# A change to a kernel

A Trainium2 kernel in raw Bass. Each change is traced through the code before it is run; then its result is given, and at the end why.

## The inputs

From the reference program:

~~~python
D_MODEL = 1024
BATCH = 1
SEQ = 256
DEPTH = 2
HEAD_DIM = 64
RET_HEADS = (3 * D_MODEL // 8) // HEAD_DIM
MOBA_HEADS = (3 * D_MODEL // 8) // HEAD_DIM
CONV_GROUPS = (D_MODEL // 4) // HEAD_DIM
RET_WIDTH = RET_HEADS * HEAD_DIM
MOBA_WIDTH = MOBA_HEADS * HEAD_DIM
CONV_WIDTH = CONV_GROUPS * HEAD_DIM
MIX_WIDTH = RET_WIDTH + MOBA_WIDTH + CONV_WIDTH
IN_WIDTH = 4 * RET_WIDTH + 3 * MOBA_WIDTH + 2 * CONV_WIDTH
D_FF = ((8 * D_MODEL // 3 + 255) // 256) * 256
RET_CHUNK = 256
RET_ROT_BASE = 10000.0
MOBA_BLOCK = 256
MOBA_TOPK = 3
MOBA_QBLOCK = 128
ROPE_THETA = 500000.0
ROPE_DIMS = HEAD_DIM // 4
CONV_KERNEL = 31
FFN_RES_WEIGHT = 0.5
EPS = 1e-6
PAD_MULT = 256
ROPE_DIM = HEAD_DIM // 4
Q_BLOCK = 128
NEG_INF = -1e30
RMS_EPS = 1e-6
NSA_HEADS = 4
NSA_CMP_LEN = 32
NSA_CMP_STRIDE = 16
NSA_CMP_HIDDEN = 128
NSA_SEL_LEN = 64
NSA_SEL_TOPK = 16
NSA_WINDOW = 512
NSA_FORCE_SCORE = 1e4
DIL_PATTERNS = ((128, 1), (512, 4), (2048, 16))
DIL_HEADS_PER_GROUP = 2
def setup_inputs(seed=0):
    out = dict(first_inputs(seed))
    for name, value in second_inputs(seed + 1).items():
        if name != "x":
            out[name + "_2"] = value
    return out
def setup_inputs(seed=0):
    import zlib
    import numpy as np
    out = dict(_drawn_inputs(seed))
    spreads = {}
    factors = {'ffn1_norm': 3.795,
     'conv_b': 2.842,
     'conv_ln_g': 5.642,
     'conv_ln_b': 6.081,
     'ffn2_norm': 5.314,
     'final_norm': 2.775,
     'norm_g_2': 3.057,
     'nsa_cmp_pe_2': 7.726}
    for name, (base, spread) in spreads.items():
        noise = np.random.default_rng([zlib.crc32(name.encode()), seed]).standard_normal(out[name].shape)
        drawn = base * np.exp(spread * noise) if base else spread * noise
        out[name] = jnp.asarray(drawn.astype(out[name].dtype))
    for name, factor in factors.items():
        out[name] = (out[name] * factor).astype(out[name].dtype)
    return out
~~~

## The kernel

This version passes the check below. Parts that the changes do not touch are left out, as marked.

~~~python
import concourse.bass as bass
from concourse import mybir
import numpy as np
from contextlib import ExitStack
F32 = mybir.dt.float32
F32R = mybir.dt.float32r
I32 = mybir.dt.int32
ALU = mybir.AluOpType
ACT = mybir.ActivationFunctionType
AX = mybir.AxisListType
P = 128
D = 1024
FF = 2816
# ... lines 14 to 20 stand in the diff
    for name, n in CONST_PARTS:
        out[name] = (at, n)
        at += n
    return out, at
def constants():
    cols, n = const_cols()
    c = np.zeros((P, n), np.float32)
    def put(name, a):
        o, w = cols[name]
        c[:, o:o + w] = np.asarray(a, np.float32).reshape(P, w)
    i = np.arange(P)[:, None]
    j = np.arange(P)[None, :]
    put("ident", np.eye(P))
    put("ones", np.ones((P, P)))
    m = np.zeros((P, 3, 2, P))
    for g, dil in enumerate((1, 4, 16)):
        off = (j >= i) if g == 0 else ((i - j) % dil == 0)
# ... lines 38 to 43 stand in the diff
    f = np.float32
    lg = np.log1p(-np.exp2(f(-5.0) - np.arange(6, dtype=np.float32))).astype(np.float32)
    dec = np.zeros((P, 6, 2 * P), np.float32)
# ... lines 47 to 86 left out
class Weights:
    def __init__(self, A):
        self.A, self.units, self.ada_at = A, [], 0
        ada = [0] * 5 + ADA_BY
        for si, kind in enumerate(SUBS):
# ... lines 92 to 97 left out
            elif kind in ("F1", "F2"):
                b = int(kind[1]) - 1
                W = A["ffn_w_in_2"][l, b]
# ... lines 101 to 112 left out
    def gemm(self, label, W, K, c0, w):
        nk = 4 if w > 256 else 8
        for k0 in range(0, K, nk):
            n = min(nk, K - k0)
            self.units.append(dict(kind="w", label=label, nk=n, w=w, per=2 if w > 256 else 4,
                                   src=[(wview(W, k0, n, c0, w), 0, w)]))
    def ada(self, upto, a, b):
        n = upto - self.ada_at
        for m in range(n):
# ... lines 122 to 124 left out
            W = self.A["ada_w_2"][l]
            self.units.insert(a + (b - a) * (2 * m + 1) // (2 * n) + m, dict(
                kind="a", label=None, nk=4, w=512, q=q, half=half,
                src=[(wview(W, 4 * half, 4, (6 * j + i) * 512, 512), 0, 512)]))
# ... lines 129 to 140 left out
    def mix1(self, l):
        A = self.A
        for n in ORDER1:
            self.gemm(n, A["w_in"][l], 8, *L1CH[n])
        W = A["w_out"][l]
# ... lines 146 to 149 left out
    def mix2(self, l, ada):
        A = self.A
        W = A["mix_w_in_2"][l]
# ... lines 153 to 161 left out
        for k0 in (0, 4):
            for h in range(2):
                self.units.append(dict(kind="w", label="wo2", nk=4, w=512, per=2,
                                       src=[(wview(A["mix_w_out_2"][l], k0, 4, 512 * h, 512), 0, 512)]))
        self.ada(ada, len(self.units) - 20, len(self.units) - 8)
class Memory:
    def __init__(self, nc, ctx):
        self.nc, self.top, self.end = nc, (nc.sbuf_base + 63) // 64 * 64, 0
        cols, NC = const_cols()
        self.cst = self.sb("cst", [P, NC])
        def C(name):
# ... lines 173 to 179 stand in the diff
        self.sin2 = C("sin2").rearrange("p (t f) -> p t f", t=2)
        self.cmpm = C("cmpm").rearrange("p (t n) -> p t n", t=2)
        self.cmp01 = C("cmp01").rearrange("p (t n) -> p t n", t=2)
        sb, at = self.sb, self.at
# ... lines 184 to 222 left out
        self.pt = [sb(f"pt{i}", [P, 768]) for i in range(2)]
        self.ptT = [sb(f"ptT{i}", [P, 768]) for i in range(2)]
        self.ym = sb("ym", [P, 2, D])
        self.small = sb("small", [P, 256])
# ... lines 227 to 231 left out
        self.qk = {n: sb("T" + n, [P, 3, S]) for n in ("rq", "rk")}
# ... lines 233 to 237 left out
        self.mv = sb("mv", [P, 2, 384])
# ... lines 239 to 245 left out
        self.qn = sb("qn", [P, 2, S])
        self.kd = sb("kd", [P, 4, S])
        self.vn = sb("vn", [P, 2, 2, 64])
        self.vd = sb("vd", [P, 2, 384])
        self.vf = sb("vf", [P, 2, 384])
        self.ng = sb("ng", [P, 2, 12])
# ... lines 252 to 263 left out
        ps = [ctx.enter_context(nc.psum_tensor(f"ps{i}", [P, 512], F32))[:, :] for i in range(4)]
        self.s45 = ctx.enter_context(nc.psum_tensor("s45", [P, 1024], F32))
        ps += [self.s45[:, 0:512], self.s45[:, 512:1024]]
        ps += [ctx.enter_context(nc.psum_tensor(f"ps{i}", [P, 512], F32))[:, :] for i in range(6, 8)]
        self.ps = ps
    def at(self, name, shape, dt, at):
        return self.nc.alloc_sbuf_tensor_at(name, shape, dt, offset=at)
    def sb(self, name, shape, dt=F32):
# ... lines 272 to 280 left out
        self.handle, self.engine, self.n, self.at = handle, engine, 0, {}
class Landed:
    def __init__(self, handle):
        self.handle, self.engine, self.n = handle, None, 0
class Signals:
    def __init__(self, sem):
        self.sub, self.turned, self.prod = (Sem(sem(n), "PE") for n in ("s_sub", "s_turned", "s_prod"))
        self.hi, self.act = (Sem(sem(n), "ACT") for n in ("s_hi", "s_act"))
        self.lo, self.vec = (Sem(sem(n), "DVE") for n in ("s_lo", "s_vec"))
        self.pow = Sem(sem("s_pow"), "POOL")
        self.raw = [Landed(sem(f"s_raw{i}")) for i in range(NR)]
        self.bias = [Landed(sem(f"s_bias{i}")) for i in range(2)]
        self.x = [Landed(sem(f"s_x{i}")) for i in range(2)]
        self.cst0, self.cst, self.rows1, self.rows2, self.misc, self.foxb, self.gain, self.out = (
            Landed(sem(n)) for n in ("s_cst0", "s_cst", "s_rows1", "s_rows2", "s_misc", "s_foxb", "s_gain", "s_out"))
# ... lines 296 to 301 left out
class Order:
    engine = None
# ... lines 304 to 308 left out
        self.free = [None] * 8
# ... lines 310 to 315 left out
        self.pt_free, self.ptT_free, self.zt_free = [None, None], [None, None], [None, None]
# ... lines 317 to 321 left out
    def new(self, sem, name):
        self.ids[name] = self.ids.get(name, 0) + 1
        return sem, (name, self.ids[name])
    def wait_ge(self, *events):
        for ev in events:
            if ev is None or self.count:
                continue
            sem, key = ev
            if sem.engine is None:
                value, at, who = key, key, sem
            else:
                (value, at), who = sem.at[key], sem.engine
            if self.seen.get(who, 0) < at:
                self.e.wait_ge(sem.handle, value)
                self.seen[who] = at
    def then_inc(self, ins, event):
        sem, key = event
        ins.then_inc(sem.handle, 1)
        self.place += 1
        if self.count:
            assert key not in sem.at, key
            sem.n += 1
            sem.at[key] = (sem.n, self.place)
# ... lines 345 to 402 left out
        done = (self.s.act if i >= 4 else self.s.vec, ("ada", q))
        self.sum_mod(q, b)
        self.keep_mod(q, s, i, b, done)
        self.free[b] = (self.s.vec, ("modsum", q)) if i in (2, 3) else done
# ... lines 407 to 438 left out
        done = self.new(self.s.act, "sq")
# ... lines 440 to 444 left out
        done = self.new(self.s.pow, "rr")
# ... lines 446 to 462 left out
        for n, (k, b, tk) in enumerate(p):
# ... lines 464 to 477 left out
        for n, (k, b, tk) in enumerate(p):
# ... lines 479 to 501 left out
        self.free[b] = (self.s.vec, ("scaled", s, 7))
# ... lines 503 to 542 left out
        done = self.new(self.s.vec, "x")
# ... lines 544 to 546 left out
        self.free[b] = self.xr[t, h] = done
    def add_part(self, t, h, b, tok, ga, done):
        pass
    def into_x(self, label, banks2, X, K, ready, ga, nx, hook, start=None, td=None):
        turned, p = nx is None, None
        for h in range(2):
# ... lines 553 to 561 left out
            if h == 0:
                b0 = b
# ... lines 564 to 636 left out
    def gate(self, t, b, w, tg, rs, done):
        pass
# ... lines 639 to 663 left out
    def scores(self, st):
        n = self.nstep
        self.nstep += 1
        st.i = n % 2
        if st.wide:
            st.base, st.bb = 0, (4, 5)
# ... lines 670 to 685 stand in the diff
        st.blocks = []
        for sgm in st.segs:
            o = sgm["o"]
            for pi, (q, k, w) in enumerate(sgm["parts"]):
                for kb in range(w // P):
                    st.blocks.append((sgm, o, pi, kb))
                    o += P
        st.turned = {}
# ... lines 694 to 700 left out
        self.pt_free[st.i] = tk
    def turn_part(self, st, r0, n, tk, tc):
# ... lines 703 to 721 stand in the diff
    def job(self, label, done):
        self.jobs.append(dict(label=label, k=0, b=None, done=done))
# ... lines 724 to 738 left out
    def turn_y(self, k, after, pos, dst):
        b = self.next_t()
        tk, th, tl = self.new(self.s.turned, "y"), self.new(self.s.act, "y"), self.new(self.s.vec, "y")
        self.y_part(k, after, pos, dst, b, tk, th, tl)
        self.free[b] = tl
        self.y_turned = tk
# ... lines 745 to 761 stand in the diff
        self.rotate_part(z, cos, sin, n, half, after, done)
        self.rt_free = done
# ... lines 764 to 766 left out
    def heads_in(self, b, tk, zi, rot, rs):
        z = self.m.zt[zi]
        for t in range(2):
            r = self.new(self.s.act, "zin")
            self.rows_part(z[:, t, 0:384], b[t], 384, tk, rs, t, ACT.Copy, self.zt_free[zi], r)
            self.free[b[t]] = r
        if rot is not None:
# ... lines 774 to 782 stand in the diff
        for t in range(2):
            r = self.new(self.s.act, "rows")
            self.rows_part(dst[:, t, 0:w], b[t], w, tk, rs, t, f, None, r)
# ... lines 786 to 789 left out
    def mix1(self, l, nx):
        m, s = self.m, self.s
        rdy = {}
# ... lines 793 to 816 left out
        def q_done(n, zi, rot):
            def done(b, tk):
                r = self.heads_in(b, tk, zi, rot, True)
                def post():
                    rdy[n] = self.heads_out(m.qk[n], zi, r)
                self.posts.append((self.taken, post))
            return done
        def v_done(n, dst, f=ACT.Copy):
# ... lines 825 to 830 left out
        done = {"c": c_done, "mv": v_done("mv", m.mv), "rv": v_done("rv", m.rv), "rg": v_done("rg", m.rg, ACT.Silu)}
        zi = 0
        for n in ORDER1:
            if n not in done:
                done[n] = q_done(n, zi, rope if n[0] == "m" else ret)
                zi = 1 - zi
# ... lines 837 to 844 left out
        steps = []
        for h in range(6):
            lo = 64 * (h % 2)
# ... lines 848 to 854 stand in the diff
        tok = conv["tok"]
        normed = (s.act, ("normed", l))
# ... lines 857 to 882 left out
        for h in range(8):
            if h < 6:
                n = self.nstep
                self.nstep += 1
                b, at = 4 + n % 2, h % 4
# ... lines 888 to 891 left out
            if h > 1:
                hh = h - 2
                at, d, t2 = heads[hh]
# ... lines 895 to 919 left out
        self.pt_free = [tk, tk]
# ... lines 921 to 942 left out
    def mix2(self, l, a, nx):
        m, s = self.m, self.s
        rdy, kdr = {}, {}
        cst = (s.cst, 16)
# ... lines 947 to 957 left out
        def n1_done(b, tk):
# ... lines 959 to 967 left out
            def post():
                rdy["qn"], tkq = self.turn_heads(lambda i, t: z[:, t, i * P:(i + 1) * P], 2, m.qn, [rdy["ro"]])
                self.zt_free[0] = tkq
                for j in range(4):
                    b = self.next_t()
                    tk, kdr[j] = self.new(s.turned, "kd"), self.new(s.act, "kd")
                    self.turn_kd(l, j, b, tk, kdr[j])
                    self.free[b] = kdr[j]
# ... lines 976 to 986 stand in the diff
            rdy["dv"] = self.rows_out(m.vd, b, tk, 384, False)
        def fv_done(b, tk):
# ... lines 989 to 1012 left out
        self.job("n0", n0_done)
        self.job("n1", n1_done)
        self.job("dq", q_done("dq", 0, rope2))
        self.job("dk", q_done("dk", 1, rope2))
# ... lines 1017 to 1023 stand in the diff
            self.job("mg", mg_done(i))
        while "qn" not in rdy:
            self.fill()
        self.cmp_blocks(l, kdr)
# ... lines 1028 to 1036 left out
        self.free[b] = (s.act, ("hidT", l))
# ... lines 1038 to 1040 left out
        self.free[b] = (s.vec, ("vbd", l, 3))
# ... lines 1042 to 1049 left out
        self.pt_free[0] = (s.turned, ("cmpp", l))
        self.free[6] = (s.act, ("cmppT", l))
        self.fill()
# ... lines 1053 to 1059 stand in the diff
                lo = 64 * (h % 2)
# ... lines 1061 to 1071 stand in the diff
            for t in range(2):
                st = Step()
                st.wide = t == 1
                w = P * (t + 1)
                parts = []
                for g in range(3):
# ... lines 1078 to 1087 stand in the diff
        ndil = len(steps)
        forgot = {}
        for h in range(6):
            lo = 64 * (h % 2)
            buf = m.zt[h % 2][:, :, :].rearrange("p t n -> p (t n)")
            lb, fm = buf[:, 0:256].rearrange("p (t q) -> p t q", t=2), buf[:, 256:640]
# ... lines 1094 to 1100 stand in the diff
                b = self.next_t()
                st.foxw = forgot[h] = (s.vec, ("fm", l, h, 1))
                self.fox_matrix(l, h, b, lb, fm)
                self.free[b] = forgot[h]
            st.pre, st.need, st.rdy = (pre0, pre1), ("fq", "fk", "fv"), rdy
# ... lines 1106 to 1200 left out
        self.free[5] = (self.s.vec, "cols1")
# ... lines 1202 to 1230 left out
class Tensor(Order):
    engine = "PE"
# ... lines 1233 to 1261 left out
    def tail(self, t, two, b, X, k, K, ready):
# ... lines 1263 to 1275 left out
        if t == 0:
            self.then_inc(ins, (s.prod, ("tail", two[0][0])))
    def sum_mod(self, q, b):
# ... lines 1279 to 1281 left out
        self.then_inc(e.matmul(m.ps[b], m.onesr[:, :], m.acl[:, :], start=False, stop=True), (s.prod, ("red", q)))
# ... lines 1283 to 1292 left out
    def spread_rr(self, s, b):
        m = self.m
        self.wait_ge((self.s.vec, ("dg", s)), self.free[b])
        self.then_inc(self.e.matmul(m.ps[b][:, 0:S], m.ones, m.dg[:, :], start=True, stop=True),
# ... lines 1297 to 1305 left out
    def score_part(self, st):
        m = self.m
        self.wait_ge(*[self.free[b] for b in st.bb], *st.w)
        for sgm in st.segs:
            o = st.base + sgm["o"]
# ... lines 1311 to 1317 stand in the diff
            sgm, o, _, _ = st.blocks[r0 + i]
            self.wait_ge(sgm["exp"], self.free[6])
            ins = self.transpose(m.ps[6][:, i * P:(i + 1) * P], m.pt[st.i][:, o:o + P])
        self.then_inc(ins, tk)
    def value_part(self, st):
        m = self.m
        for sgm in st.segs:
            idx = [i for i, bl in enumerate(st.blocks) if bl[0] is sgm]
            o = st.i * 128 + sgm["t"] * 64
            for n, i in enumerate(idx):
                _, _, pi, kb = st.blocks[i]
# ... lines 1329 to 1331 left out
        self.then_inc(ins, st.valued)
    def y_part(self, k, after, pos, dst, b, tk, th, tl):
        m = self.m
        self.wait_ge(*after, self.free[b])
        for i in range(2):
            for t in range(2):
# ... lines 1338 to 1344 stand in the diff
            for t in range(2):
                ins = self.transpose(m.ps[b][:, i * 256 + t * P:i * 256 + (t + 1) * P], z(b0 + i, t))
        self.then_inc(ins, tk)
# ... lines 1348 to 1361 left out
    def ret_scores(self, l, h, b, d, after, free, done):
# ... lines 1363 to 1367 left out
        ins = e.matmul(m.ps[b][:, 256:384], k[:, P:S], q[:, P:S], start=True, stop=True)
        self.then_inc(ins, (self.s.prod, ("rets", l, h)))
# ... lines 1370 to 1376 left out
    def turn_kd(self, l, j, b, tk, done):
        m = self.m
        self.wait_ge((self.s.vec, ("vn", l)), self.free[b])
        self.transpose(m.ps[b][:, 0:P], m.dup[:, 0, j, :])
        self.then_inc(self.transpose(m.ps[b][:, P:S], m.dup[:, 1, j, :]), tk)
    def fox_sums(self, l, b):
# ... lines 1383 to 1386 left out
        ins = e.matmul(m.ps[b][:, 8:14], m.tri[:, 0:P], m.logf[:, 1, :], start=False, stop=True)
        self.then_inc(ins, (self.s.prod, ("fsum", l)))
    def cmp_hidden(self, l, kv, b):
# ... lines 1390 to 1395 left out
        self.then_inc(ins, (self.s.prod, ("cmp1", l, kv)))
# ... lines 1397 to 1402 left out
    def cmp_kv(self, l, b):
# ... lines 1404 to 1408 left out
        ins = e.matmul(m.ps[b][:, 64:128], m.ptT[0][:, 256:384], m.w2d[:, l, 2, :], start=True, stop=True)
        self.then_inc(ins, (s.prod, ("kv", l)))
# ... lines 1411 to 1436 left out
        ins = e.matmul(m.ps[b][:, 128:256], lb[:, 1, :], m.tri[:, 0:P], start=False, stop=True)
        self.then_inc(ins, (self.s.prod, ("fmx", l, h)))
    def branch(self, j, hs, nk, kpos, br, banks):
        m, s, e, X = self.m, self.s, self.e, self.k.X
# ... lines 1441 to 1451 left out
class Scalar(Order):
    engine = "ACT"
    def begin(self):
        k, m, s, e = self.k, self.m, self.s, self.e
        e.dma_start(m.cst[:, 0:258], k.A["cst"][:, 0:258]).then_inc(s.cst0.handle, 16)
        for i, n in enumerate(("ffn1_norm", "mix_norm", "ffn2_norm")):
            e.dma_start(m.rows1[16 * i:16 * i + 16, :], k.A[n].rearrange("l (k p) -> (l k) p", p=P)).then_inc(s.rows1.handle, 16)
    def setup_parts(self, b):
# ... lines 1460 to 1464 left out
        self.wait_ge((s.vec, "angabs"), (s.cst, 16))
        self.then_inc(e.activation(m.cos1[:, :, :], m.an[2][:, :, :], ACT.Sin, scale=-1.0, bias=m.phalf[:, 1:2]),
# ... lines 1467 to 1471 left out
        ins = self.e.activation(m.wh[j % NH][:, 0:n], m.raw[u % NR][:, k0 * w:k0 * w + n], ACT.Copy)
        self.then_inc(ins, (s.hi, j))
    def split_acc(self, q):
        m, s = self.m, self.s
        self.wait_ge((s.vec, ("mac", q, 7)), (s.prod, ("red", q - 1)) if q else None)
        self.then_inc(self.e.activation(m.ach[:, :], m.acc[q % 2][:, :], ACT.Copy), (s.act, ("ach", q)))
    def keep_mod(self, q, s, i, b, done):
# ... lines 1479 to 1482 left out
        self.wait_ge((self.s.prod, ("red", q)), self.gab_free[s % 2])
        self.then_inc(self.e.activation(m.gaB[s % 2][:, o:o + 512], m.ps[b], ACT.Copy,
                                        scale=1.0 if s % 3 == 1 else 0.5), done)
# ... lines 1486 to 1496 left out
    def v_hi(self, k, b, tk, s, done):
        m = self.m
        self.wait_ge(tk, self.ada[s][3])
        for kk in range(2):
            ins = self.e.activation(m.vT[:, k + kk, :], m.ps[b][:, kk * 256:(kk + 1) * 256], ACT.Copy,
                                    scale=m.Gc[s % 2][:, k + kk:k + kk + 1])
# ... lines 1503 to 1506 left out
        ins = self.e.activation(m.xh[:, k, :], m.vT[:, k, :], ACT.Identity, bias=m.shc[s % 2][:, k:k + 1])
        self.then_inc(ins, (self.s.act, ("shh", s, k)))
    def gate(self, t, b, w, tg, rs, done):
        m = self.m
        self.wait_ge(tg, self.sg_free[t], self.rr_at if rs else None)
        if rs:
            ins = self.e.activation(m.sg[t][:, 0:w], m.ps[b][:, 0:w], ACT.Silu, scale=m.rr[:, t:t + 1])
        else:
            ins = self.e.activation(m.sg[t][:, 0:w], m.ps[b][:, 0:w], ACT.Silu)
        self.then_inc(ins, done)
    def h_part(self, c, i, b, tk, th, tl):
# ... lines 1518 to 1520 left out
        self.then_inc(self.e.activation(m.hTh[:, k:k + 2, :].rearrange("p k s -> p (k s)"), m.ps[b], ACT.Copy), th)
    def score_part(self, st):
# ... lines 1523 to 1530 stand in the diff
        self.wait_ge(tk, self.ptT_free[st.i])
        ins = self.e.activation(m.ptT[st.i][:, r0 * P:(r0 + n) * P], m.ps[6][:, 0:n * P], ACT.Copy)
        self.then_inc(ins, tc)
    def y_part(self, k, after, pos, dst, b, tk, th, tl):
# ... lines 1535 to 1543 stand in the diff
        self.wait_ge(tk, self.rr_at if rs else None, after)
        if rs:
            ins = self.e.activation(dst, m.ps[b][:, 0:w], f, scale=m.rr[:, t:t + 1])
        else:
            ins = self.e.activation(dst, m.ps[b][:, 0:w], f)
        self.then_inc(ins, done)
    def glu(self, b, tk, u):
        m = self.m
        for t in range(2):
            self.wait_ge(tk, self.rr_at, self.zt_free[0])
            self.then_inc(self.e.activation(m.zt[0][:, t, 0:256], m.ps[b[t]][:, 256:512], ACT.Sigmoid,
                                            scale=m.rr[:, t:t + 1]), (self.s.act, ("sigmoid", u[t][1])))
# ... lines 1556 to 1558 left out
        ins = self.e.activation(m.upad[:, :, 30:286], m.ps[b].rearrange("p (c s) -> p c s", c=2), ACT.Copy)
# ... lines 1560 to 1565 left out
    def conv_norm(self, l, i):
        m = self.m
        if i == 7:
            self.wait_ge((self.s.vec, ("cn", l, 6)))
            self.then_inc(self.e.activation(m.ym[:, :, 768:1024], m.yc[:, :, :], ACT.Silu), (self.s.act, ("normed", l)))
# ... lines 1571 to 1575 left out
    def nsa_rows(self, l, after):
        m = self.m
        self.wait_ge((self.s.vec, ("gatesin", l)))
        self.then_inc(self.e.activation(m.ng[:, :, :], m.ng[:, :, :], ACT.Sigmoid), (self.s.act, ("gates", l)))
# ... lines 1580 to 1588 left out
    def fox_rows(self, l, b, t, tk, done):
# ... lines 1590 to 1592 left out
        self.then_inc(self.e.activation(m.logf[:, t, :], m.ps[b][:, 384:390], ACT.Copy), done)
    def fox_forget(self, l, after):
# ... lines 1595 to 1597 left out
        self.then_inc(e.activation(ab, ab, ACT.Exp, scale=-1.0), (s.act, ("fexp", l)))
        self.wait_ge((s.act, ("fexp", l)))
        self.then_inc(e.activation(ab, ab, ACT.Ln, bias=1.0), (s.act, ("flog", l)))
    def cmp_hidden(self, l, kv, b):
        m = self.m
        self.wait_ge((self.s.prod, ("cmp1", l, kv)), self.pt_free[kv])
        self.then_inc(self.e.activation(m.pt[kv][0:15, 512:640], m.ps[b][0:15, 0:P], ACT.Silu), (self.s.act, ("hid", l, kv)))
# ... lines 1605 to 1610 left out
    def cmp_scores(self, l, qn):
        p15 = self.k.p15
        self.wait_ge((self.s.vec, ("cmpc", l)))
        self.then_inc(self.e.activation(p15, p15, ACT.Exp, scale=0.125), (self.s.act, ("cmpe", l)))
    def cmp_turn_p(self, l):
        m = self.m
        self.wait_ge((self.s.turned, ("cmpp", l)))
        self.then_inc(self.e.activation(m.ptT[0][:, 384:640], m.ps[6][:, 0:256], ACT.Copy), (self.s.act, ("cmppT", l)))
# ... lines 1619 to 1625 left out
        g = self.m.gts[:, t, br, 512 * hf:512 * hf + 512]
        self.wait_ge(after)
        self.then_inc(self.e.activation(g, g, ACT.Sigmoid), (self.s.act, ("gated", l, br, hf, t)))
class Vector(Order):
    engine = "DVE"
    def own(self, ins, name):
        ev = self.new(self.s.vec, name)
        self.then_inc(ins, ev)
        return ev
    def begin(self):
        m, s = self.m, self.s
        self.wait_ge((s.turned, "rows1"))
        self.then_inc(self.e.tensor_copy(m.cols1[:, :], m.ps[5][:, 0:104]), (s.vec, "cols1"))
    def setup_parts(self, b):
# ... lines 1640 to 1649 left out
        self.wait_ge((s.vec, "posf"), (s.cst, 16))
        for i in range(2):
            ins = e.tensor_scalar(m.an[0][:, i, :], m.inv, m.posf[:, i:i + 1], None, ALU.mult)
        self.wait_ge(self.own(ins, "turns"))
        magic = 12582912.0
        ins = e.tensor_scalar(a1, a0, float(np.float32(1 / (2 * np.pi))), magic, ALU.mult, ALU.add)
        self.wait_ge(self.own(ins, "turns"))
        ins = e.tensor_scalar(a1, a1, -magic, None, ALU.add)
        self.wait_ge(self.own(ins, "turns"))
# ... lines 1659 to 1661 left out
        for c in (c1, c2, c3):
            ins = e.scalar_tensor_tensor(out=a0, in0=a1, scalar=-c, in1=a0, op0=ALU.mult, op1=ALU.add)
            self.wait_ge(self.own(ins, "turns"))
        pi = float(np.nextafter(np.float32(np.pi), np.float32(0)))
        self.then_inc(e.tensor_scalar(a0, a0, pi, -pi, ALU.min, ALU.max), (s.vec, "angle"))
# ... lines 1667 to 1677 left out
        ins = self.e.tensor_tensor(m.wl[j % NH][:, 0:n], m.raw[u % NR][:, k0 * w:k0 * w + n], hi, ALU.subtract)
# ... lines 1679 to 1684 left out
        ins = self.e.scalar_tensor_tensor(out=a, in0=m.raw[u % NR][:, k * 512:k * 512 + 512], scalar=m.condT[:, kk:kk + 1],
                                          in1=a if kk else m.bt[q % 2][:, :], op0=ALU.mult, op1=ALU.add)
        self.then_inc(ins, (s.vec, ("mac", q, kk)))
    def split_acc(self, q):
        m, s = self.m, self.s
        self.wait_ge((s.act, ("ach", q)))
        self.then_inc(self.e.tensor_tensor(m.acl[:, :], m.acc[q % 2][:, :], m.ach[:, :].bitcast(F32), ALU.subtract),
                      (s.vec, ("acl", q)))
    def keep_mod(self, q, s, i, b, done):
# ... lines 1694 to 1698 left out
        self.wait_ge((self.s.prod, ("red", q)))
        ins = e.tensor_tensor(v, v, m.ident.unsqueeze(1).broadcast_to([P, 4, P]), ALU.mult)
        self.wait_ge(self.own(ins, "picked"))
        if i < 2:
            self.wait_ge(self.col_free[s % 2])
            self.then_inc(e.tensor_reduce(m.shc[s % 2][:, o:o + 4], v, AX.X, ALU.add), done)
# ... lines 1705 to 1710 left out
    def scale_part(self, summed, done):
        m, e = self.m, self.e
        self.wait_ge(*[self.sq[t, h] for t in range(2) for h in range(2)])
        ins = e.tensor_tensor(m.ms[:, 0:2], m.ssq[:, 0:2], m.ssq[:, 2:4], ALU.add)
        self.wait_ge(self.own(ins, "squares"))
        self.then_inc(e.tensor_scalar(m.ms[:, 2:4], m.ms[:, 0:2], 1.0 / D, EPS, ALU.mult, ALU.add), summed)
# ... lines 1717 to 1727 left out
        ins = self.e.tensor_tensor(m.vT[:, k:k + 2, :], m.ps[b].rearrange("p (k s) -> p k s", k=2),
                                   m.Gc[s % 2][:, k:k + 2].unsqueeze(2).broadcast_to([P, 2, S]), ALU.mult)
# ... lines 1730 to 1736 left out
    def shifted_hi(self, s, k, b):
        m = self.m
        v = m.vT[:, k, :]
        self.wait_ge((self.s.prod, ("spread", s)), self.v_at[k // 2])
# ... lines 1741 to 1744 left out
        ins = self.e.scalar_tensor_tensor(out=m.xl[:, k, :], in0=m.vT[:, k, :], scalar=m.shc[s % 2][:, k:k + 1],
                                          in1=m.xh[:, k, :].bitcast(F32), op0=ALU.add, op1=ALU.subtract)
        self.then_inc(ins, (self.s.vec, ("shl", s, k)))
    def add_part(self, t, h, b, tok, ga, done):
# ... lines 1749 to 1755 left out
        else:
            self.wait_ge(self.ada[ga[0]][4 + h])
            ins = e.tensor_tensor(m.ps[b], m.ps[b], m.gaB[ga[0] % 2][:, h * 512:(h + 1) * 512], ALU.mult)
            self.wait_ge(self.own(ins, "gained"))
# ... lines 1760 to 1772 left out
    def h_part(self, c, i, b, tk, th, tl):
        m = self.m
        k = 4 * c + i
        hi, lo = (a[:, k:k + 2, :].rearrange("p k s -> p (k s)") for a in (m.hTh, m.hTl))
# ... lines 1777 to 1822 stand in the diff
        self.then_inc(self.e.tensor_tensor(lo, self.m.ps[b], hi.bitcast(F32), ALU.subtract), tl)
    def rotate_part(self, z, cos, sin, n, half, after, done):
        m, e = self.m, self.e
        c = cos.unsqueeze(2).broadcast_to([P, 2, n, half])
# ... lines 1827 to 1833 left out
        self.wait_ge(self.own(e.tensor_tensor(r[3], x1, s, ALU.mult), "turned"))
        e.tensor_tensor(x1, r[0], r[1], ALU.subtract)
        self.then_inc(e.tensor_tensor(x2, r[2], r[3], ALU.add), done)
# ... lines 1837 to 1845 left out
    def tap(self, l, k, c, after, done):
        m, e = self.m, self.e
        w = m.cols2[:, (2 * l + c) * 31 + k:(2 * l + c) * 31 + k + 1]
        a, src = m.cacc[:, c, :], m.upad[:, c, k:k + 256]
# ... lines 1850 to 1855 left out
    def conv_norm(self, l, i):
# ... lines 1857 to 1871 left out
        if i == 1:
            self.wait_ge(self.own(e.tensor_scalar(s0, s0, 1.0 / 64, None, ALU.mult), "mean"))
# ... lines 1874 to 1876 left out
        elif i == 3:
            self.wait_ge(self.own(e.tensor_reduce(three(s1), z4, AX.X, ALU.add), "var"))
# ... lines 1879 to 1888 left out
    def ret_scores(self, l, h, b, d, after, free, done):
        m, e = self.m, self.e
        self.wait_ge((self.s.prod, ("rets", l, h)), free, (self.s.cst, 16))
# ... lines 1892 to 1900 left out
        ins = e.tensor_reduce(sm0.rearrange("p (t h) -> p t h", t=2), q.rearrange("p t (h e) -> p t h e", e=64), AX.X, ALU.add)
# ... lines 1902 to 1904 left out
        ins = e.tensor_tensor(g, g, y, ALU.mult)
        self.wait_ge(self.own(ins, "gated"), (s.pow, ("retrr", l, j)))
        ins = e.tensor_tensor(q.rearrange("p t (h e) -> p t h e", e=64), g.rearrange("p t (h e) -> p t h e", e=64),
                              sm2.rearrange("p (t h) -> p t h", t=2).unsqueeze(3).broadcast_to([P, 2, 2, 64]), ALU.mult)
# ... lines 1909 to 1913 left out
        for j, src in enumerate((z[:, :, 256:320], z[:, :, 320:384], z[:, :, 384:448], z1[:, :, 0:64])):
# ... lines 1915 to 1917 left out
        self.then_inc(e.tensor_copy(m.vn[:, :, 1, :], z1[:, :, 64:128]), (s.vec, ("vn", l)))
# ... lines 1919 to 1928 left out
        ins = e.tensor_scalar(lf, lf, 0.0, None, ALU.min)
        self.wait_ge(self.own(ins, "least"), (s.act, ("flog", l)))
        self.then_inc(e.tensor_tensor(lf, lf, ab, ALU.subtract), (s.vec, ("lf", l)))
    def fox_sums(self, l, b):
        m, s = self.m, self.s
        self.wait_ge((s.prod, ("fsum", l)))
        src = m.ps[b][:, 0:16].rearrange("p (t n) -> p t n", t=2)[:, :, 0:6]
        self.then_inc(self.e.tensor_copy(m.cq[:, :, :], src), (s.vec, ("cq", l)))
    def cmp_blocks(self, l, kdr):
        m, s, e = self.m, self.s, self.e
        e.memset(m.small[:, 128:192], 0.0)
        for kv in range(2):
            pe = m.cols3[:, (2 * l + kv) * 16:(2 * l + kv) * 16 + 16].unsqueeze(2)
            blk = m.ptT[kv][:, 0:240].rearrange("p (j n) -> p j n", j=16)
            src = m.kd[:, kv, 0:256].rearrange("p (n j b) -> p j n b", b=2, j=8)[:, :, :, 0]
# ... lines 1944 to 2007 left out
        ins = e.scalar_tensor_tensor(out=fm[:, P:3 * P], in0=m.ps[b][:, 0:256], scalar=m.cq[:, 1, h:h + 1], in1=m.causal,
                                     op0=ALU.subtract, op1=ALU.subtract)
# ... lines 2010 to 2013 left out
        done = (s.vec, ("gprod", l, hf, bi, t))
# ... lines 2015 to 2033 left out
    engine = "POOL"
# ... lines 2035 to 2037 left out
        ins = self.e.tensor_tensor(m.rr[:, :], m.ms[:, 2:4], m.phalf[:, 0:1].broadcast_to([P, 2]), ALU.pow)
# ... lines 2039 to 2049 left out
        ins = self.e.tensor_tensor(sm2, sm1, m.phalf[:, 0:1].broadcast_to([P, 4]), ALU.pow)
        self.then_inc(ins, (s.pow, ("retrr", l, j)))
class Sync(Order):
    engine = "SP"
    def begin(self):
        k, m, s, e = self.k, self.m, self.s, self.e
        A, cst = k.A, k.A["cst"]
# ... lines 2057 to 2078 left out
    def load(self, u, after):
# ... lines 2080 to 2085 left out
        for piece in un["src"]:
            src, c0, w = piece[:3]
            k0, k1 = piece[3:] if len(piece) > 3 else (0, un["nk"])
            self.e.dma_start(view[:, k0:k1, c0:c0 + w], src).then_inc(self.s.raw[u % NR].handle, 16)
    def bias_row(self, q, after):
# ... lines 2091 to 2096 left out
        src = self.k.A["ada_b_2"][l:l + 1, o:o + 512]
        self.e.dma_start(self.m.bt[q % 2][0:1, :], src).then_inc(self.s.bias[q % 2].handle, 16)
    def fox_forget(self, l, after):
        self.wait_ge(self.foxb_free)
        src = self.k.A["fox_f_bias_2"][l].partition_broadcast(P)
        self.e.dma_start(self.m.small[:, 208:214], src).then_inc(self.s.foxb.handle, 16)
    def load_w1(self, l, after):
        self.wait_ge(after)
        for kv in range(2):
            dst = self.m.w1b[kv][:, :].rearrange("p (j n) -> p j n", n=128)
            src = self.k.A["nsa_cmp_w1_2"][l, kv].rearrange("(j p) n -> p j n", p=P)
            self.e.dma_start(dst, src).then_inc(self.s.w1[kv].handle, 16)
    def load_gain(self, n):
        self.wait_ge(self.gab_free[0] if n else None)
        src = self.k.A["final_norm_g_2" if n else "final_norm"].partition_broadcast(P)
# ... lines 2112 to 2119 left out
class Kernel:
# ... lines 2121 to 2126 left out
        self.X, self.Y, self.Y1, self.H = (self.parts(*self.halves[n]) for n in ("x", "y", "y1", "h"))
        self.p15 = m.pt[0][:, 0:256].rearrange("p (t h n) -> p t h n", t=2, h=4)[:, :, :, 0:15]
    def parts(self, hi, lo):
# ... lines 2130 to 2133 left out
        for engine in (Tensor, Scalar, Vector, Pool, Sync):
# ... lines 2135 to 2156 left out
def kernel(**inputs):
# ... lines 2158 to 2163 left out
    for name, a in given.items():
        arrays[f"in_{name}"] = a
        A[name] = nc.dram_tensor(f"in_{name}", a.shape, mybir.dt.from_np(a.dtype), kind="ExternalInput").ap()
# ... lines 2167 to 2170 left out
~~~

## The check

Each version is built for the chip and then run in the instruction-level simulator with its race detector on. The run must end, and the outputs must be finite and agree with the reference within bounds. A version can fail by a data race, a semaphore race, a deadlock, NaN or inf, wrong values, a read of memory that it has not written, or a refusal by the build. The simulator fills memory that was never written with NaN and refuses most reads of bytes that still belong to an earlier tile.

## Change 1, to the kernel above

~~~diff
--- before.py
+++ after.py
@@ -14,7 +14,7 @@
 S = 256
 NEG = -1e30
 EPS = 1e-6
-CONST_PARTS = [("ident", 128), ("ones", 128), ("phalf", 2), ("masks", 3 * 256), ("causal", 256), ("decay", 6 * 256),
+CONST_PARTS = [("ident", 128), ("ones", 128), ("phalf", 2), ("masks", 3 * 256), ("masks0", 3 * 128), ("causal", 256), ("decay", 6 * 256),
                ("tri", 256), ("cos2", 16), ("sin2", 16), ("inv", 40), ("cmpm", 30), ("cmp01", 30)]
 def const_cols():
     at, out = 0, {}
@@ -38,6 +38,7 @@
         m[:, g, 0] = np.where(off, 0.0, NEG)
         m[:, g, 1] = np.where((j <= i) & ((i - j) % dil == 0), 0.0, NEG)
     put("masks", m)
+    put("masks0", m[:, :, 1])
     cm = np.zeros((P, 2, P))
     cm[:, 1] = np.where(j <= i, 0.0, NEG)
     put("causal", cm)
@@ -173,7 +174,7 @@
             o, w = cols[name]
             return self.cst[:, o:o + w]
         self.ident, self.ones, self.tri, self.phalf = C("ident"), C("ones"), C("tri"), C("phalf")
-        self.masks = C("masks").rearrange("p (g k) -> p g k", g=3)
+        self.masks, self.masks0 = C("masks"), C("masks0")
         self.causal, self.inv = C("causal"), C("inv")
         self.decay = C("decay").rearrange("p (h c) -> p h c", h=6)
         self.cos2 = C("cos2").rearrange("p (t f) -> p t f", t=2)
@@ -670,16 +671,14 @@
         else:
             st.base, st.bb = 512 * (n % 2), (4 + n % 2,)
         st.w = [w for name in st.need for w in st.rdy[name]] + st.w
-        st.scored = self.new(self.s.prod, "score")
         for sgm in st.segs:
             sgm["w"] = sum(w for _, _, w in sgm["parts"])
-            for name in ("sum", "neg", "rec"):
-                sgm[name] = self.new(self.s.vec, name)
-            sgm["max"] = self.new(self.s.vec, "max")
+            sgm["scored"] = self.new(self.s.prod, "score")
+            sgm["least"] = self.new(self.s.vec, "least")
             sgm["exp"] = self.new(self.s.act, "exp")
         self.score_part(st)
         for b in st.bb:
-            self.free[b] = st.segs[-1]["sum"]
+            self.free[b] = st.segs[-1]["least"]
     def score_part(self, st):
         pass
     def turn(self, st):
@@ -703,19 +702,18 @@
         pass
     def values(self, st):
         st.valued = self.new(self.s.prod, "value")
-        for sgm in st.segs:
-            sgm["out"] = self.new(self.s.vec, "out")
+        st.done = self.new(self.s.vec, "out")
         self.value_part(st)
         self.ptT_free[st.i] = st.valued
-        st.done = self.free[7] = st.segs[-1]["out"]
+        self.free[7] = st.done
     def value_part(self, st):
         pass
-    def pair_step(self, i, qT, kT, v, mask, outf, w, scale=0.125):
+    def pair_step(self, i, qT, kT, v, mask, col, w, scale=-0.125):
         st = Step()
         st.wide = False
         st.segs = [dict(t=0, o=0, parts=[(qT[:, 0:P], kT[:, 0:P], P)], mask=mask[:, P:2 * P] if mask is not None else None),
                    dict(t=1, o=P, parts=[(qT[:, P:S], kT[:, 0:S], S)], mask=mask)]
-        st.v, st.out, st.w, st.fox, st.foxw, st.scale, st.pre = (lambda pi, kb: v(kb)), outf, list(w), None, None, scale, None
+        st.v, st.col, st.w, st.fox, st.foxw, st.scale, st.pre = (lambda pi, kb: v(kb)), col, list(w), None, None, scale, None
         st.need, st.rdy, st.gate = (), None, None
         st.sm = self.m.small[:, 8 * (i % 8):8 * (i % 8) + 8]
         return st
@@ -745,17 +743,17 @@
         return tl
     def y_part(self, k, after, pos, dst, b, tk, th, tl):
         pass
-    def turn_heads(self, z, nb, dst, after):
+    def turn_heads(self, z, nb, dst, after, scale=1.0):
         out = []
         for b0 in range(0, nb, 2):
             b = self.next_t()
             n = min(2, nb - b0)
             tk, r = self.new(self.s.turned, "z"), self.new(self.s.act, "z")
-            self.heads_part(z, b0, n, dst, after, b, tk, r)
+            self.heads_part(z, b0, n, dst, after, scale, b, tk, r)
             self.free[b] = r
             out.append(r)
         return out, tk
-    def heads_part(self, z, b0, n, dst, after, b, tk, r):
+    def heads_part(self, z, b0, n, dst, after, scale, b, tk, r):
         pass
     def rotate(self, z, cos, sin, n, half, after):
         done = self.new(self.s.vec, "rot")
@@ -774,9 +772,9 @@
             cos, sin, half, w = rot
             r = self.rotate(z[:, :, 0:384].rearrange("p t (n f) -> p t n f", f=64), cos, sin, 6, half, [r, w])
         return r
-    def heads_out(self, dst, zi, after):
+    def heads_out(self, dst, zi, after, scale=1.0):
         z = self.m.zt[zi]
-        d, tk = self.turn_heads(lambda i, t: z[:, t, i * P:(i + 1) * P], 3, dst, [after])
+        d, tk = self.turn_heads(lambda i, t: z[:, t, i * P:(i + 1) * P], 3, dst, [after], scale)
         self.zt_free[zi] = tk
         return d
     def rows_out(self, dst, b, tk, w, rs, f=ACT.Copy):
@@ -848,7 +846,7 @@
             steps.append(self.pair_step(
                 h, m.qk["mq"][lo:lo + 64, h // 2, :], m.qk["mk"][lo:lo + 64, h // 2, :],
                 lambda kb, h=h: m.mv[:, kb, 64 * h:64 * h + 64], m.causal,
-                lambda t, h=h: m.ym[:, t, 384 + 64 * h:448 + 64 * h], rdy["mq"] + rdy["mk"] + rdy["mv"]))
+                384 + 64 * h, rdy["mq"] + rdy["mk"] + rdy["mv"]))
         self.attention(steps, step_fill)
         ymoba = steps[-1].done
         taps(31)
@@ -976,11 +974,11 @@
                 self.pt_free = [tk, tk]
             self.posts.append((self.taken, post))
         rope2 = (m.cos2, m.sin2, 8, cst)
-        def q_done(n, zi, rot):
+        def q_done(n, zi, rot, scale=1.0):
             def done(b, tk):
                 r = self.heads_in(b, tk, zi, rot, False)
                 def post():
-                    rdy[n] = self.heads_out(m.qk[n], zi, r)
+                    rdy[n] = self.heads_out(m.qk[n], zi, r, scale)
                 self.posts.append((self.taken, post))
             return done
         def dv_done(b, tk):
@@ -1017,7 +1015,7 @@
         for _ in range(6):
             self.fill()
         self.job("dv", dv_done)
-        self.job("fq", q_done("fq", 0, None))
+        self.job("fq", q_done("fq", 0, None, -0.125))
         self.job("fk", q_done("fk", 1, None))
         self.job("fv", fv_done)
         for i in range(6):
@@ -1053,7 +1051,6 @@
         self.cmp_values(l, rdy["gates"])
         self.ptT_free = [(s.prod, ("cmpv", l))] * 2
         self.free[7] = (s.vec, ("cmpy", l, 1))
-        ycur = {(t, h): (s.vec, ("cmpy", l, t)) for t in range(2) for h in range(4)}
         steps = []
         for which in range(2):
             for h in range(4):
@@ -1061,11 +1058,9 @@
                 st = self.pair_step(
                     len(steps), m.qn[lo:lo + 64, h // 2, :], m.kd[lo:lo + 64, 2 + which, :],
                     lambda kb, which=which: m.vn[:, kb, which, :], m.causal,
-                    lambda t, h=h: m.ym[:, t, 64 * h:64 * h + 64],
-                    rdy["qn"] + [kdr[2 + which], rdy["vn"]])
-                st.gate = lambda t, h=h, which=which: m.ng[:, t, 3 * h + 1 + which:3 * h + 2 + which]
-                st.before = lambda t, h=h: ycur[t, h]
-                st.after = lambda t, ev, h=h: ycur.update({(t, h): ev})
+                    64 * h, rdy["qn"] + [kdr[2 + which], rdy["vn"]])
+                st.gate = m.ng[:, :, 3 * h + 1 + which]
+                st.before = (lambda st=steps[h]: st.done) if which else (lambda: (s.vec, ("cmpy", l, 1)))
                 steps.append(st)
         nnsa = len(steps)
         for h in range(2):
@@ -1078,10 +1073,10 @@
                     hh = 2 * g + h
                     lo = 64 * (hh % 2)
                     parts.append((m.qk["dq"][lo:lo + 64, hh // 2, t * P:(t + 1) * P], m.qk["dk"][lo:lo + 64, hh // 2, 0:w], w))
-                st.segs = [dict(t=t, o=0, parts=parts, mask=m.masks[:, :, P:2 * P] if t == 0 else m.masks)]
+                st.segs = [dict(t=t, o=0, parts=parts, mask=m.masks if t else m.masks0)]
                 st.v = lambda pi, kb, h=h: m.vd[:, kb, 64 * (2 * pi + h):64 * (2 * pi + h) + 64]
-                st.out = lambda t, h=h: m.ym[:, t, 256 + 64 * h:320 + 64 * h]
-                st.w, st.fox, st.foxw, st.scale, st.pre, st.gate = [], None, None, 0.125, None, None
+                st.col = 256 + 64 * h
+                st.w, st.fox, st.foxw, st.scale, st.pre, st.gate = [], None, None, -0.125, None, None
                 st.need, st.rdy = ("dq", "dk", "dv"), rdy
                 st.sm = m.small[:, 8 * (len(steps) % 8):8 * (len(steps) % 8) + 8]
                 steps.append(st)
@@ -1094,7 +1089,7 @@
             st = self.pair_step(
                 len(steps), m.qk["fq"][lo:lo + 64, h // 2, :], m.qk["fk"][lo:lo + 64, h // 2, :],
                 lambda kb, h=h: m.vf[:, kb, 64 * h:64 * h + 64], None,
-                lambda t, h=h: m.ym[:, t, 384 + 64 * h:448 + 64 * h], [], scale=1.0)
+                384 + 64 * h, [], scale=1.0)
             def pre0(st, h=h, lb=lb):
                 self.fox_spread(l, h, lb, forgot[h - 2] if h > 1 else self.zt_free[h])
             def pre1(st, h=h, lb=lb, fm=fm):
@@ -1311,7 +1306,7 @@
             for q, k, w in sgm["parts"]:
                 ins = self.e.matmul(m.s45[:, o:o + w], q, k, start=True, stop=True)
                 o += w
-        self.then_inc(ins, st.scored)
+            self.then_inc(ins, sgm["scored"])
     def turn_part(self, st, r0, n, tk, tc):
         m = self.m
         for i in range(n):
@@ -1338,7 +1333,7 @@
                 ins = self.transpose(m.ps[b][:, i * 256 + t * P:i * 256 + (t + 1) * P],
                                      m.ym[:, t, k[i] * P:(k[i] + 1) * P])
         self.then_inc(ins, tk)
-    def heads_part(self, z, b0, n, dst, after, b, tk, r):
+    def heads_part(self, z, b0, n, dst, after, scale, b, tk, r):
         m = self.m
         self.wait_ge(*after, self.free[b])
         for i in range(n):
@@ -1523,8 +1518,8 @@
         m = self.m
         for sgm in st.segs:
             t, d = sgm["t"], m.pt[st.i][:, sgm["o"]:sgm["o"] + sgm["w"]]
-            self.wait_ge(sgm["neg"])
-            self.then_inc(self.e.activation(d, d, ACT.Exp, bias=st.sm[:, 2 + t:3 + t], scale=st.scale,
+            self.wait_ge(sgm["least"])
+            self.then_inc(self.e.activation(d, d, ACT.Exp, bias=st.sm[:, t:t + 1], scale=-1.0,
                                             accum_out=st.sm[:, 4 + t:5 + t]), sgm["exp"])
     def turn_part(self, st, r0, n, tk, tc):
         m = self.m
@@ -1535,9 +1530,10 @@
         hi = self.k.halves[dst][0][:, pos:pos + 2, :].rearrange("p k s -> p (k s)")
         self.wait_ge(tk)
         self.then_inc(self.e.activation(hi, self.m.ps[b], ACT.Copy), th)
-    def heads_part(self, z, b0, n, dst, after, b, tk, r):
+    def heads_part(self, z, b0, n, dst, after, scale, b, tk, r):
         self.wait_ge(tk)
-        ins = self.e.activation(dst[:, b0:b0 + n, :].rearrange("p k s -> p (k s)"), self.m.ps[b][:, 0:n * 256], ACT.Copy)
+        ins = self.e.activation(dst[:, b0:b0 + n, :].rearrange("p k s -> p (k s)"), self.m.ps[b][:, 0:n * 256], ACT.Copy,
+                                scale=scale)
         self.then_inc(ins, r)
     def rows_part(self, dst, b, w, tk, rs, t, f, after, done):
         m = self.m
@@ -1777,46 +1773,37 @@
         self.wait_ge(th)
         self.then_inc(self.e.tensor_tensor(lo, m.ps[b], hi.bitcast(F32), ALU.subtract), tl)
     def score_part(self, st):
-        m, e = self.m, self.e
+        m = self.m
         for sgm in st.segs:
             o, w, t = sgm["o"], sgm["w"], sgm["t"]
-            d, src = m.pt[st.i][:, o:o + w], m.s45[:, st.base + o:st.base + o + w]
-            mx, neg = st.sm[:, t:t + 1], st.sm[:, 2 + t:3 + t]
-            self.wait_ge(st.scored, self.pt_free[st.i], (self.s.cst, 16))
-            if st.fox is None and len(sgm["mask"].shape) == 2:
-                ins = e.tensor_tensor_reduce(d, src, sgm["mask"], 1.0, -3e38, ALU.add, ALU.max, mx)
-                self.then_inc(ins, sgm["sum"])
-                self.wait_ge(sgm["sum"])
-            else:
-                if st.fox is None:
-                    n = sgm["mask"].shape[2]
-                    ins = e.tensor_tensor(d.rearrange("p (g k) -> p g k", k=n), src.rearrange("p (g k) -> p g k", k=n),
-                                          sgm["mask"], ALU.add)
-                else:
-                    self.wait_ge(st.foxw)
-                    ins = e.scalar_tensor_tensor(out=d, in0=src, scalar=0.125, in1=st.fox(t), op0=ALU.mult, op1=ALU.subtract)
-                self.then_inc(ins, sgm["sum"])
-                self.wait_ge(sgm["sum"])
-                self.then_inc(e.tensor_reduce(mx, d, AX.X, ALU.max), sgm["max"])
-                self.wait_ge(sgm["max"])
-            self.then_inc(e.tensor_scalar(neg, mx, -st.scale, None, ALU.mult), sgm["neg"])
-            self.wait_ge(sgm["exp"])
-            self.then_inc(e.reciprocal(st.sm[:, 6 + t:7 + t], st.sm[:, 4 + t:5 + t]), sgm["rec"])
+            self.wait_ge(sgm["scored"], self.pt_free[st.i], (self.s.cst, 16), st.foxw)
+            ins = self.e.tensor_tensor_reduce(m.pt[st.i][:, o:o + w], m.s45[:, st.base + o:st.base + o + w],
+                                              sgm["mask"] if st.fox is None else st.fox(t), st.scale, 3e38,
+                                              ALU.add, ALU.min, st.sm[:, t:t + 1])
+            self.then_inc(ins, sgm["least"])
     def value_part(self, st):
         m, e = self.m, self.e
-        for sgm in st.segs:
-            t = sgm["t"]
-            r, at = st.sm[:, 6 + t:7 + t], st.i * 128 + t * 64
-            o = m.ps[7][:, at:at + 64]
-            self.wait_ge(st.valued, sgm["rec"])
-            if st.gate is None:
-                self.then_inc(e.tensor_scalar(st.out(t), o, r, None, ALU.mult), sgm["out"])
-                continue
-            f = m.small[:, 80 + t:81 + t]
-            self.wait_ge(self.own(e.tensor_tensor(f, r, st.gate(t), ALU.mult), "weight"), st.before(t))
-            ins = e.scalar_tensor_tensor(out=st.out(t), in0=o, scalar=f, in1=st.out(t), op0=ALU.mult, op1=ALU.add)
-            self.then_inc(ins, sgm["out"])
-            st.after(t, sgm["out"])
+        at, c = st.i * 128, slice(st.col, st.col + 64)
+        t0, n = st.segs[0]["t"], len(st.segs)
+        r = st.sm[:, 6:6 + n]
+        self.wait_ge(st.segs[-1]["exp"])
+        ins = e.reciprocal(r, st.sm[:, 4 + t0:4 + t0 + n])
+        self.wait_ge(self.own(ins, "inverse"))
+        if n == 1:
+            self.wait_ge(st.valued)
+            ins = e.tensor_scalar(m.ym[:, t0, c], m.ps[7][:, at + 64 * t0:at + 64 * t0 + 64], r, None, ALU.mult)
+        elif st.gate is None:
+            self.wait_ge(st.valued)
+            ins = e.tensor_tensor(m.ym[:, :, c], m.ps[7][:, at:at + 128].rearrange("p (t e) -> p t e", t=2),
+                                  r.unsqueeze(2).broadcast_to([P, 2, 64]), ALU.mult)
+        else:
+            f = m.small[:, 80:82]
+            self.wait_ge(self.own(e.tensor_tensor(f, st.gate, r, ALU.mult), "weight"), st.before(), st.valued)
+            for t in range(2):
+                y = m.ym[:, t, c]
+                ins = e.scalar_tensor_tensor(out=y, in0=m.ps[7][:, at + 64 * t:at + 64 * t + 64], scalar=f[:, t:t + 1], in1=y,
+                                             op0=ALU.mult, op1=ALU.add)
+        self.then_inc(ins, st.done)
     def y_part(self, k, after, pos, dst, b, tk, th, tl):
         hi, lo = (a[:, pos:pos + 2, :].rearrange("p k s -> p (k s)") for a in self.k.halves[dst])
         self.wait_ge(th)
~~~

### Trace

1. The diff, in order.
- `CONST_PARTS` gains `("masks0", 3 * 128)`: 384 fp32 columns of `cst`.
- `constants()` adds `put("masks0", m[:, :, 1])`.
- `Memory` keeps `masks` flat and adds `masks0`.
- `scores`: one `scored` event per segment instead of one per step. `sum`/`max`/`neg`/`rec` become `least`, and `free[4]`/`free[5]` come from the last segment's `least`.
- `values`: one `st.done` per step, and `free[7]` is that event.
- `pair_step`: `outf` becomes `col`, and the scale default becomes -0.125.
- `turn_heads`/`heads_part`/`heads_out`/`q_done`: a scale argument, with `fq` at -0.125.
- Callers: `col`, `gate` as [P,2], `before` per step, flat masks for the dilated steps.
- Tensor `score_part`: the increment moves inside the segment loop.
- Scalar `score_part`: bias is the `least` column, scale is -1.
- Vector `score_part`: one `tensor_tensor_reduce`. Vector `value_part`: one reciprocal and a merged output.

2. Constants. `m` is [P,3,2,128], so flat `masks` has column g*256 + half*128 + k. A dilated step with t=1 has three parts of w=256 at offsets 0, 256 and 512, which is the same order. With t=0 there are three parts of 128, and `m[:, :, 1]` flattens to g*128 + k. This matches. `begin` loads `cst[:, 0:258]`, that is ident + ones + phalf = 128+128+2 = 258, and `masks0` comes after that, so the first piece is unchanged. The load of the rest is in omitted lines. Growth is 384*4 = 1536 bytes per partition, and the SBUF total cannot be formed from the printed lines.

3. Sign and scale, pair steps. Does -0.125 with a mask of -1e30 still mask? The old call passed 1.0 in the scale position, so it does not show whether scale acts on `in0` or on the sum. The Trainium skill does not say. If scale acts on the sum, `d` = -0.125*(s+mask), masked entries are +1.25e29, and the minimum is -0.125*max s. ACT computes exp(-d + least) = exp(0.125*(s - max)), with masked entries going to 0. That is right. The other reading would break every masked step; it is unknown builder behaviour and carries no verdict.

4. Sign and scale, fox steps. `fq` is turned with scale -0.125, a power of two and so exact. Scores are then -0.125*s. The printed `fox_matrix` line subtracts `m.causal`, so masked entries are +1e30. The old `d` was 0.125*s - fox; the new one is -0.125*s + fox, its exact negative, with scale 1.0. The minimum then gives -max. Either reading of scale works here. `st.foxw` moves into the one `wait_ge`, and a None there is skipped by `if ev is None`. Closed.

5. Statistics columns. `least` writes column t (0 or 1), exp accumulates in 4+t, and reciprocals go to `6:6 + n`. For a dilated step with t=1, n=1 and t0=1: the source is column 5, the destination column 6, and the reader uses `r` = column 6. For a pair, 4:6 goes to 6:8. `self.wait_ge(st.segs[-1]["exp"])` names the last exp; the first exp was issued earlier on ACT, whose queue the skill's PSUM page calls strict FIFO. `self.own(ins, "inverse")` is waited on before `r` is used, so the same-engine read-after-write is fenced. `sm` slots turn over every 8 steps.

6. `value_part` operands. `ps[7][:, at:at+128]` viewed as [P,2,64] matches the PE write offset `st.i * 128 + sgm["t"] * 64`. `r` broadcast is in SBUF, so there is one PSUM tensor input. `f = m.small[:, 80:82]` matches the [P,2] gate, and its write is waited on through `own(...,"weight")`. The two `scalar_tensor_tensor` instructions write different t rows of `ym`, and the increment on the second suffices on an in-order Vector queue. `st.before()` for which=0 is `cmpy(l,1)`; for which=1 it is `steps[h].done`, already set because step h was emitted four steps earlier. Closed.

7. Liveness. Formerly DVE waited for exp inside `score_part`. Now that wait is in `value_part`. The exp needs only `least`, which DVE issues earlier, so the cycle DVE to ACT to DVE does not close. `pt_free` still guards `pt[i]`, and `turn_part` still waits on `sgm["exp"]` before PE reads `pt`.

8. The moved PE increment. For a pair step, `wide` is False, `base` = 512*(n%2) and `bb` = (4 + n%2,). With n even, segment 0 covers `s45` columns 0:128 and segment 1 columns 128:384, both in bank 4 and on all 128 partitions. PE issues:
 - matmul 0 into `m.s45[:, 0:128]`, then `then_inc(ins, sgm["scored"])` (value v);
 - matmul 1 into `m.s45[:, 128:384]`, then its own increment (v+1).
 DVE for segment 0 executes `self.wait_ge(sgm["scored"], ...)` at v, then reads `m.s45[:, 0:128]`.
 Is anything between matmul 1 and that read? The other waits are `pt_free[st.i]`, `cst` and `foxw`. `pt_free` belongs to a turn of an earlier step, `cst` to a setup load, and `foxw` to a DVE event. None follows matmul 1. PE has no wait between the two matmuls either: the only `wait_ge` stands before the loop.

9. Is this a conflict although the columns differ? The skill's PSUM page states that a TensorE write and a VectorE read in the same bank and quadrant at once raise `PSUM_COLLISION`, disjoint columns included, and that a guard must go by bank x quadrant, not by address. The old code incremented `st.scored` only after the last matmul of the step, so both matmuls had finished before any DVE read. For odd n the same holds in bank 5 with columns 512:640 and 640:896.

10. Can the overlap really occur? Matmul 1 streams 256 columns of fp32 right behind matmul 0. If DVE already stands at its wait, it starts as v lands, while matmul 1 is in flight. Six moba steps, eight nsa steps and six fox steps per layer have this shape. When DVE is late, the two may not meet in time, but no semaphore orders them.

11. Dilated steps. They have one segment, so `scored` follows all three matmuls, also where t=1 spans banks 4 and 5. No conflict there. Bank release `free[b] = st.segs[-1]["least"]` is the last read of the bank, so the next step's writes stay ordered.

12. Weighing. Arithmetic, columns, gates and liveness hold, apart from the meaning of scale (step 3) and an SBUF total that cannot be formed. The fault met first is in the first moba pair step: DVE reads segment 0 of bank 4 or 5 while PE may write segment 1 of the same bank, unordered. The expected result is a report of a PSUM bank conflict. The doubt left is whether the detector judges by bank or only by bytes, since the bytes are disjoint.

Verdict before the run: it fails with a data race (chance of passing: 27 in 100).

### Result

The version failed with a data race.

~~~text
PsumBankConflict: PSUM bank conflict (core 0): DVE READ(s45) and the earlier PE WRITE(s45) both use PSUM bank 4, partitions 0-31, and nothing orders them: the earlier instruction is PE instruction #1082 and engine DVE is only synchronized with PE instructions through #1081.
Prior Instruction I-9938 :  PE Matmult out=[dt.float32@s45_set+128:[[1024, 128], [1, 256]]] in=[dt.float32@Tmk_124_set:[[768, 64], [1, 256]], dt.float32@Tmq_123_set+128:[[768, 64], [1, 128]]] start_tensor_calc=True stop_tensor_calc=True tile_size=(64, 128) tile_position=(0, 0)  update:S[s_prod]++1
Current Instruction I-4652 : DVE TENSOR_TENSOR_REDUCE_ADD_MIN wait:S[s_prod]>=2 out=[dt.float32@pt0_105_set:[[768, 128], [1, 128]], dt.float32@small_110_set:[[256, 128], [1, 1]]] in=[dt.float32@s45_set:[[1024, 128], [1, 128]], dt.float32@cst_49_set+1538:[[3590, 128], [1, 128]], 300000000000000000000000000000000000000, -0.125] isa_opcode=174 verify=True op_name=TENSOR_TENSOR_REDUCE_ADD_MIN rd1_en=True subdim=0 shape=CustomDveShape.TTSS imm2=0.0 row=1 perf_max=0 stateful=False 
~~~

## Trying a fix

Step 8 found this fault. PE #1082 is matmul 1, writing `s45` from column 128; DVE's reduce over columns 0:128 waits only for `s_prod` 2, covering PE #1081. Every bank read must instead follow the last segment's `scored`.

~~~diff
--- before.py
+++ after.py
@@ -1777,5 +1777,5 @@
         for sgm in st.segs:
             o, w, t = sgm["o"], sgm["w"], sgm["t"]
-            self.wait_ge(sgm["scored"], self.pt_free[st.i], (self.s.cst, 16), st.foxw)
+            self.wait_ge(st.segs[-1]["scored"], self.pt_free[st.i], (self.s.cst, 16), st.foxw)
             ins = self.e.tensor_tensor_reduce(m.pt[st.i][:, o:o + w], m.s45[:, st.base + o:st.base + o + w],
                                               sgm["mask"] if st.fox is None else st.fox(t), st.scale, 3e38,
~~~

The last segment's event follows every matmul of the step, so no DVE read of a step can meet a PE write of the same step in bank 4 or 5. PE never waits for the first `least` between its matmuls, so no cycle arises, and semaphore counts and space stay unchanged. One-segment steps behave as before. The remaining risk is a fault hidden by the early stop: the meaning of scale in the masked reduce, or the merged value operands. Chance of passing: 85 in 100.

The patched version read memory that it had not written, or went out of bounds.

~~~text
RuntimeError: Attempt to read data for sbuf tensor pt1_106 (id: 63) accessed memory that's potentially conflicting with
  - hTh_87 (line 271, 
~~~

### A second try, on top of the first

The bank conflict is gone; a second fault of change 1 now shows. The cut message names a read of `pt1` bytes that `hTh` overlaps, but neither engine nor step. `new` numbers events per engine by name, and `scores` calls it on every engine with `"least"`. `fox_forget` already has `self.own(ins, "least")`, which runs `new` on Vector alone. From there Vector's number is one ahead. Vector's own takes a number, and the next segment is then one higher on Vector than elsewhere. ACT therefore waits for the preceding event and its in-place Exp may read `pt` before DVE writes it; `free[b]` releases early for PE too. Likely this met `pt1` after the feed-forward. The shared events need a name that Vector uses nowhere alone: `"max"`, freed by the change and sound before it.

~~~diff
--- before.py
+++ after.py
@@ -675,5 +675,5 @@
             sgm["w"] = sum(w for _, _, w in sgm["parts"])
             sgm["scored"] = self.new(self.s.prod, "score")
-            sgm["least"] = self.new(self.s.vec, "least")
+            sgm["least"] = self.new(self.s.vec, "max")
             sgm["exp"] = self.new(self.s.act, "exp")
         self.score_part(st)
~~~

Every engine now numbers the segment minimum alike, so ACT's Exp and PE's bank reuse wait for the right DVE instruction. The old `"max"` calls are gone, so no key repeats, and semaphore totals and space stay the same. The new `"inverse"` name is Vector's alone in the printed code; a left-out shared use would repeat the slip. Wrong values in the later steps remain possible, since the run had not reached its comparison. Chance of passing: 88 in 100.

The patched version passed the check.

The pass shows that both mends together are enough in the simulator; the patched version was not run on a chip. It cures both faults, and the `"max"` rename was not run without the first mend. The patch gives up starting the first reduce while the second matmul runs, so the first segment's `scored` is now waited on by nothing. Which segment is the first one shifted depends on an order of sublayers and calls that stands in left-out lines. The cut message names no reader, so that ACT's Exp made the refused read is inferred; the rename is the only difference between the last two runs. `own` still counts in the same names as the shared calls of `new`, a place to mend.

## Why change 1 failed

The deciding rule is on the Trainium skill's PSUM page: a TensorE write and a VectorE read of one bank and quadrant must be ordered even on disjoint columns. The single `st.scored` after the last matmul protected these lines. On a chip, by that page, an overlap of the two raises `PSUM_COLLISION` and can give wrong data (not run).

The second rule is the kernel's own: engines agree on an event's key only if each has called `new` equally often under that name by that event. The separate `sum`, `neg` and `max` kept it.

The trace in hindsight. Steps 8 and 9 found the first fault, with the right cause.

Step 11 is false in "so the next step's writes stay ordered": once the counts differ, PE's key for a step's last `least` names an earlier DVE increment. Step 7's liveness conclusion stands, but its "The exp needs only `least`" puts ACT's Exp behind DVE's write only if ACT and DVE mean the same event. Step 12's list of what holds leaves this second fault out.

The first result settles step 12's doubt: the detector judges by bank, not bytes. The pass of the patched version, which keeps the operands and the constants, settles for the simulator step 3's question about scale and step 2's open space total. Those steps rested on unprinted builder behaviour and left-out lines.

To carry over. When one completion event is split per segment, check that every PE write to the same PSUM bank and quadrant after the earlier event is still ordered against the read that the event releases. When an event is renamed, search for engine-local calls that count under the same name.
